# Intra-chunk score computation of the HGRN branch rewritten from full 128-wide products to 32-position windows, with new masks and staging tiles

A Trainium2 kernel in Tile, reviewed for correctness before it was run.

## The reference

~~~python
import jax, jax.numpy as jnp
from jax import lax
import numpy as np
D_MODEL = 1024
BATCH = 1
SEQ = 512
DEPTH = 1
N_META = 16
HGRN_DK = 128
HGRN_HEADS = D_MODEL // HGRN_DK
HGRN_DV = D_MODEL // HGRN_HEADS
HGRN_WIDTH = HGRN_HEADS * HGRN_DK
CHUNK = 64
POOL_WINDOWS = (2, 4, 8, 16)
POOL_GROUPS = len(POOL_WINDOWS)
POOL_GROUP_DIM = 128
POOL_WIDTH = POOL_GROUPS * POOL_GROUP_DIM
D_FF = -(-8 * D_MODEL // (3 * 256)) * 256
EPS = 1e-6
SPLIT_SIZES = (HGRN_WIDTH, HGRN_WIDTH, HGRN_HEADS * HGRN_DV, HGRN_HEADS * HGRN_DV,
               POOL_WIDTH, D_MODEL, D_MODEL)
SPLIT_POINTS = tuple(int(v) for v in np.cumsum(SPLIT_SIZES)[:-1])
IN_WIDTH = int(sum(SPLIT_SIZES))
kernel_name = "hgrn2_pool_gated_hybrid"
def rmsnorm(x, g):
    xf = x.astype(jnp.float32)
    y = xf * lax.rsqrt(jnp.mean(xf * xf, axis=-1, keepdims=True) + EPS)
    return (y * g.astype(jnp.float32)).astype(x.dtype)
def hgrn2_chunked(q, k, v, log_f):
    B, L, H, DK = q.shape
    DV = v.shape[-1]
    nc = L // CHUNK
    def to_chunks(t):
        return t.reshape(B, nc, CHUNK, H, t.shape[-1]).transpose(1, 0, 3, 2, 4)
    qc, kc, vc, gc = to_chunks(q), to_chunks(k), to_chunks(v), to_chunks(log_f)
    causal = jnp.tril(jnp.ones((CHUNK, CHUNK), dtype=bool))[None, None, :, :, None]
    def step(S, inp):
        qi, ki, vi, gi = inp
        b = jnp.cumsum(gi, axis=2)
        b_last = b[:, :, -1:, :]
        o_inter = jnp.einsum('bhtd,bhde->bhte', qi * jnp.exp(b), S)
        diff = b[:, :, :, None, :] - b[:, :, None, :, :]
        decay = jnp.exp(jnp.where(causal, diff, -jnp.inf))
        scores = jnp.einsum('bhtd,bhsd,bhtsd->bhts', qi, ki, decay)
        o_intra = jnp.einsum('bhts,bhse->bhte', scores, vi)
        S_new = (jnp.exp(b_last)[:, :, 0, :, None] * S
                 + jnp.einsum('bhsd,bhse->bhde', ki * jnp.exp(b_last - b), vi))
        return S_new, o_inter + o_intra
    S0 = jnp.zeros((B, H, DK, DV), dtype=jnp.float32)
    _, o = lax.scan(step, S0, (qc, kc, vc, gc))
    return o.transpose(1, 0, 3, 2, 4).reshape(B, L, H, DV)
def causal_multiscale_pool(u):
    B, L, _ = u.shape
    uf = u.astype(jnp.float32).reshape(B, L, POOL_GROUPS, POOL_GROUP_DIM)
    cs = jnp.cumsum(uf, axis=1)
    pos = jnp.arange(1, L + 1, dtype=jnp.float32)
    outs = []
    for gi, w in enumerate(POOL_WINDOWS):
        c = cs[:, :, gi]
        shifted = jnp.pad(c, ((0, 0), (w, 0), (0, 0)))[:, :L]
        cnt = jnp.minimum(pos, float(w))[None, :, None]
        outs.append((c - shifted) / cnt - uf[:, :, gi])
    return jnp.stack(outs, axis=2)
def setup_inputs(seed: int = 0) -> dict:
    key = jax.random.key(seed)
    ks = jax.random.split(key, 17)
    f32 = jnp.float32
    def w(k, shape, fan_in):
        return jax.random.normal(k, shape, f32) * (fan_in ** -0.5)
    def gain(k, shape):
        return 1.0 + 0.02 * jax.random.normal(k, shape, f32)
    return {
        "x": jax.random.normal(ks[0], (BATCH, SEQ, D_MODEL), f32),
        "meta_tokens": jax.random.normal(ks[1], (N_META, D_MODEL), f32),
        "norm_mix_g": gain(ks[2], (DEPTH, D_MODEL)),
        "w_in": w(ks[3], (DEPTH, D_MODEL, IN_WIDTH), D_MODEL),
        "lb_raw": 0.5 * jax.random.normal(ks[4], (DEPTH + 1, HGRN_WIDTH), f32),
        "hgrn_norm_g": gain(ks[5], (DEPTH, HGRN_DV)),
        "pool_w": w(ks[6], (DEPTH, POOL_GROUPS, POOL_GROUP_DIM, POOL_GROUP_DIM), POOL_GROUP_DIM),
        "pool_scale": gain(ks[7], (DEPTH, POOL_WIDTH)),
        "w_branch_a": w(ks[8], (DEPTH, HGRN_HEADS * HGRN_DV, D_MODEL), HGRN_HEADS * HGRN_DV),
        "w_branch_b": w(ks[9], (DEPTH, POOL_WIDTH, D_MODEL), POOL_WIDTH),
        "w_out": w(ks[10], (DEPTH, D_MODEL, D_MODEL), D_MODEL),
        "norm_ffn_g": gain(ks[11], (DEPTH, D_MODEL)),
        "w_ffn_gate": w(ks[12], (DEPTH, D_MODEL, D_FF), D_MODEL),
        "w_ffn_up": w(ks[13], (DEPTH, D_MODEL, D_FF), D_MODEL),
        "w_ffn_down": w(ks[14], (DEPTH, D_FF, D_MODEL), D_FF),
        "norm_final_g": gain(ks[15], (D_MODEL,)),
    }
def reference(x, meta_tokens, norm_mix_g, w_in, lb_raw, hgrn_norm_g, pool_w, pool_scale,
              w_branch_a, w_branch_b, w_out, norm_ffn_g, w_ffn_gate, w_ffn_up, w_ffn_down,
              norm_final_g):
    f32 = jnp.float32
    B = x.shape[0]
    meta = jnp.broadcast_to(meta_tokens[None].astype(x.dtype), (B, N_META, D_MODEL))
    h = jnp.concatenate([meta, x], axis=1)
    L = h.shape[1]
    pad = CHUNK - N_META
    lb_all = jnp.cumsum(jax.nn.softmax(lb_raw.astype(f32), axis=0), axis=0)
    def front_pad_heads(t):
        return jnp.pad(t, ((0, 0), (pad, 0), (0, 0))).reshape(B, pad + L, HGRN_HEADS, -1)
    for l in range(DEPTH):
        n = rmsnorm(h, norm_mix_g[l])
        proj = n @ w_in[l]
        zq, zf, zi, zog, zpool, zga, zgb = jnp.split(proj, SPLIT_POINTS, axis=-1)
        lb = lb_all[l]
        q = jax.nn.silu(zq.astype(f32))
        f = lb + (1.0 - lb) * jax.nn.sigmoid(zf.astype(f32))
        k = 1.0 - f
        log_f = jnp.log(f)
        v = zi.astype(f32)
        o = hgrn2_chunked(front_pad_heads(q), front_pad_heads(k),
                          front_pad_heads(v), front_pad_heads(log_f))[:, pad:]
        o = rmsnorm(o, hgrn_norm_g[l]).reshape(B, L, HGRN_HEADS * HGRN_DV)
        y_a = (o * jax.nn.silu(zog.astype(f32))).astype(h.dtype)
        pooled = causal_multiscale_pool(zpool)
        y_b = jnp.einsum('blgc,gcd->blgd', pooled, pool_w[l].astype(f32)).reshape(B, L, POOL_WIDTH)
        y_b = (y_b * pool_scale[l].astype(f32)).astype(h.dtype)
        merged = (jax.nn.sigmoid(zga) * (y_a @ w_branch_a[l])
                  + jax.nn.sigmoid(zgb) * (y_b @ w_branch_b[l]))
        h = h + merged @ w_out[l]
        n2 = rmsnorm(h, norm_ffn_g[l])
        h = h + (jax.nn.silu(n2 @ w_ffn_gate[l]) * (n2 @ w_ffn_up[l])) @ w_ffn_down[l]
    return rmsnorm(h, norm_final_g)[:, N_META:]
_drawn_inputs = setup_inputs
def setup_inputs(seed=0):
    import zlib
    import numpy as np
    out = dict(_drawn_inputs(seed))
    spreads = {}
    factors = {'meta_tokens': 2.872,
     'norm_mix_g': 4.128,
     'lb_raw': 3.059,
     'hgrn_norm_g': 23.577,
     'pool_scale': 22.086,
     'norm_ffn_g': 15.952,
     'norm_final_g': 8.171}
    for name, (base, spread) in spreads.items():
        noise = np.random.default_rng([zlib.crc32(name.encode()), seed]).standard_normal(out[name].shape)
        drawn = base * np.exp(spread * noise) if base else spread * noise
        out[name] = __import__('jax').numpy.asarray(drawn.astype(out[name].dtype))
    for name, factor in factors.items():
        out[name] = (out[name] * factor).astype(out[name].dtype)
    return out
~~~

## The kernel before

This version passed the check below.

~~~python
from contextlib import ExitStack
import concourse.bass as bass
import concourse.tile as tile
from concourse import mybir
from concourse.masks import make_identity
from concourse._compat import with_exitstack
F32 = mybir.dt.float32
F32R = mybir.dt.float32r
I32 = mybir.dt.int32
AF = mybir.ActivationFunctionType
ALU = mybir.AluOpType
AX = mybir.AxisListType
P = 128
D = 1024
T = 512
NM = 16
TT = T + NM
KT = D // P
NH = 8
NG = 4
NC = T // P
POOL = 512
DFF = 2816
NF = DFF // P
EPS = 1e-6
O_Q, O_F, O_I, O_OG, O_P, O_GA, O_GB = 0, 1024, 2048, 3072, 4096, 4608, 5632
def f32(ap):
    return ap.bitcast(F32)
@with_exitstack
def hybrid_layer(ctx: ExitStack, tc: tile.TileContext, x, meta_tokens, norm_mix_g, w_in, lb_raw,
                 hgrn_norm_g, pool_w, pool_scale, w_branch_a, w_branch_b, w_out, norm_ffn_g,
                 w_ffn_gate, w_ffn_up, w_ffn_down, norm_final_g, out):
    nc = tc.nc
    cst = ctx.enter_context(tc.tile_pool(name="cst", bufs=1))
    wp = ctx.enter_context(tc.tile_pool(name="wp", bufs=3))
    big = ctx.enter_context(tc.tile_pool(name="big", bufs=1))
    g4 = ctx.enter_context(tc.tile_pool(name="g4", bufs=22))
    sm = ctx.enter_context(tc.tile_pool(name="sm", bufs=2))
    psm = ctx.enter_context(tc.tile_pool(name="psm", bufs=5, space=bass.MemoryType.PSUM))
    psh = ctx.enter_context(tc.tile_pool(name="psh", bufs=3, space=bass.MemoryType.PSUM))
    w_in = w_in[0]
    w_branch_a, w_branch_b, w_out = w_branch_a[0], w_branch_b[0], w_out[0]
    w_ffn_gate, w_ffn_up, w_ffn_down = w_ffn_gate[0], w_ffn_up[0], w_ffn_down[0]
    def g4t(name, dt=F32, shape=(P, 1024)):
        return g4.tile(list(shape), dt, tag="g4", name=name)
    def t5(name, cols=T):
        return sm.tile([P, TT], F32, tag="t5", name=name, bufs=8)[:, 0:cols]
    def bank(pool, name):
        return pool.tile([P, 512], F32, tag=pool.name, name=name)
    xt = []
    for c in range(NC):
        t = g4t(f"x{c}")
        xt.append(t)
    xm = g4t("xm")
    gmb = g4t("gmb")
    prow = cst.tile([32, P], F32, name="prow")
    pw = cst.tile([P, 4, P], F32, name="pw")
    def load_x(c):
        nc.sync.dma_start(xt[c], x[0, c * P:(c + 1) * P, :])
    ident = cst.tile([P, P], F32, name="ident")
    make_identity(nc, ident)
    mhalf = cst.tile([P, 4], F32, name="mhalf")
    nc.gpsimd.memset(mhalf, -0.5)
    mask = cst.tile([P, 7, 64], F32, name="mask")
    maski = mask.bitcast(I32)
    def keep(m, nb, h, step, lo, hi):
        m = m.rearrange("p (b h) -> p b h", h=h)
        nc.gpsimd.affine_select(out=m, in_=m, compare_op=ALU.is_ge, fill=0.0, base=-lo,
                                pattern=[[-step, nb], [0, h]], channel_multiplier=1)
        nc.gpsimd.affine_select(out=m, in_=m, compare_op=ALU.is_ge, fill=0.0, base=hi,
                                pattern=[[step, nb], [0, h]], channel_multiplier=-1)
    def make_masks():
        nc.gpsimd.memset(mask, 1.0)
        keep(mask[:, 0, :], 64, 1, 2, 0, 0)
        keep(mask[:, 1, :], 64, 1, 2, 0, 0)
        keep(mask[:, 2, :], 64, 1, 2, 1, 1)
        for li, h in enumerate((2, 4, 8, 16)):
            keep(mask[:, 3 + li, :], 64 // h, h, 2 * h, 0, h - 1)
    class Weights:
        def __init__(self):
            self.src, self.raw, self.parts, self.used = [], [], [], 0
        def add(self, src, kt, cols):
            self.src.append((src, kt, cols))
        def load(self, n):
            while len(self.raw) < min(n, len(self.src)):
                i = len(self.raw)
                src, kt, cols = self.src[i]
                raw = wp.tile([P, kt, cols], F32, tag="wr", name=f"wr{i}")
                nc.sync.dma_start(raw, src.rearrange("(k p) c -> p k c", p=P))
                self.raw.append(raw)
        def split(self, n):
            n = min(n, len(self.src))
            self.load(n)
            while len(self.parts) < n:
                self.high()
                self.low()
        def high(self):
            i = len(self.parts)
            _, kt, cols = self.src[i]
            h = wp.tile([P, kt, cols], F32R, tag="wh", name=f"wh{i}")
            nc.scalar.copy(out=h, in_=self.raw[i])
            self.parts.append([h])
        def low(self, eng=nc.vector):
            i = len(self.parts) - 1
            _, kt, cols = self.src[i]
            l = wp.tile([P, kt, cols], F32R, tag="wl", name=f"wl{i}")
            eng.tensor_sub(l, self.raw[i], f32(self.parts[i][0]))
            self.parts[i].append(l)
        def get(self, ahead=1):
            i = self.used
            self.used += 1
            self.split(i + 1 + ahead)
            self.load(i + 3 + ahead)
            return self.parts[i]
    W = Weights()
    def add_rows(w, rows, c0, cols, kn):
        for r in range(0, rows, kn * P):
            W.add(w[r:r + kn * P, c0:c0 + cols], kn, cols)
    def mm3(ps, sh, sl, mh, ml, first=True, last=True):
        nc.tensor.matmul(ps, sh, mh, start=first, stop=False)
        nc.tensor.matmul(ps, sh, ml, start=False, stop=False)
        nc.tensor.matmul(ps, sl, mh, start=False, stop=last)
    def rstd_of(ss, n, dim, name, rows=P):
        r = sm.tile([P, 4], F32, tag="rstd", name=name, bufs=6)
        nc.gpsimd.tensor_scalar(out=r[:rows, :n], in0=ss[:rows], scalar1=1.0 / dim, scalar2=EPS,
                                op0=ALU.mult, op1=ALU.add)
        nc.gpsimd.tensor_tensor(out=r[:rows, :n], in0=r[:rows, :n], in1=mhalf[:rows, :n], op=ALU.pow)
        return r
    def add_branch_b(j):
        add_rows(w_in, D, O_GB + j * 256, 256, 4)
        add_rows(w_branch_b, POOL, j * 256, 256, 4)
    def add_group(g):
        for o in (O_F, O_I, O_Q):
            add_rows(w_in, D, o + g * 256, 256, 4)
    add_group(0)
    for j in range(2):
        add_rows(w_in, D, O_P + j * 256, 256, 4)
    add_group(1)
    add_branch_b(0)
    add_branch_b(1)
    add_group(2)
    add_branch_b(2)
    add_group(3)
    add_branch_b(3)
    for j in range(4):
        add_rows(w_in, D, O_OG + j * 256, 256, 4)
    for j in range(4):
        add_rows(w_in, D, O_GA + j * 256, 256, 4)
        add_rows(w_branch_a, D, j * 256, 256, 4)
    for half in range(2):
        add_rows(w_out, D, half * 512, 512, 2)
    for j in range(NF // 2):
        add_rows(w_ffn_gate, D, j * 256, 256, 4)
        add_rows(w_ffn_up, D, j * 256, 256, 4)
    for half in range(2):
        add_rows(w_ffn_down, DFF, half * 512, 512, 2)
    nTh = big.tile([P, KT, TT], F32R, tag="bigA", name="nTh")
    nTl = big.tile([P, KT, TT], F32R, tag="bigB", name="nTl")
    def squares(src, rows, name):
        sq = g4t(f"sq_{name}")
        ss = sm.tile([P, 1], F32, tag="ss", name=f"ss_{name}", bufs=4)
        nc.scalar.activation(sq[:rows], src[:rows], AF.Square, accum_out=ss[:rows])
        return rstd_of(ss, 1, D, f"r_{name}", rows)
    def scale_rows(src, r, rows, gb, name):
        n = g4t(f"n_{name}")
        for q in range(2):
            qs = slice(q * 512, (q + 1) * 512)
            nc.vector.scalar_tensor_tensor(out=n[:rows, qs], in0=src[:rows, qs], scalar=r[:rows, 0:1],
                                           in1=gb[:rows, qs], op0=ALU.mult, op1=ALU.mult)
        return n
    def norm_rows(src, rows, gb, name):
        return scale_rows(src, squares(src, rows, name), rows, gb, name)
    def transposes(n, rows, name, q, pool=psh):
        ps = bank(pool, f"tp_{name}{q}")
        for j in range(4):
            k = 4 * q + j
            nc.tensor.transpose(ps[:, j * P:j * P + rows], n[:rows, k * P:(k + 1) * P],
                                ident[:rows, :rows])
        return ps.rearrange("p (k t) -> p k t", t=P)[:, :, :rows]
    def high_part(v, rows, th, col, q):
        nc.scalar.copy(out=th[:, 4 * q:4 * q + 4, col:col + rows], in_=v)
    def low_part(v, rows, th, tl, col, q):
        nc.vector.tensor_sub(tl[:, 4 * q:4 * q + 4, col:col + rows], v,
                             f32(th[:, 4 * q:4 * q + 4, col:col + rows]))
    def to_feature_major(n, rows, th, tl, col, name):
        for q in range(2):
            v = transposes(n, rows, name, q)
            high_part(v, rows, th, col, q)
            low_part(v, rows, th, tl, col, q)
    load_x(0)
    nc.sync.dma_start(gmb, norm_mix_g[0].partition_broadcast(P))
    load_x(1)
    W.load(1)
    nc.sync.dma_start(prow[0:16], lb_raw.rearrange("l (h p) -> (l h) p", p=P))
    nc.sync.dma_start(prow[16:20], pool_scale.rearrange("l (h p) -> (l h) p", p=P))
    nc.sync.dma_start(prow[20:21], hgrn_norm_g)
    nc.sync.dma_start(prow[21:29], norm_mix_g.rearrange("l (h p) -> (l h) p", p=P))
    load_x(2)
    W.load(2)
    nc.sync.dma_start(xm[:NM], meta_tokens)
    load_x(3)
    W.load(3)
    nc.sync.dma_start(pw, pool_w[0].rearrange("g c d -> c g d"))
    par = cst.tile([P, 29], F32, name="par")
    lmx = cst.tile([P, 8], F32, name="lmx")
    le = cst.tile([P, 16], F32, name="le")
    lb = cst.tile([P, 8], F32, name="lb")
    oml = cst.tile([P, 8], F32, name="oml")
    pscale = par[:, 16:20]
    hgain = par[:, 20:21]
    def load_parameters():
        pps = bank(psm, "pps")
        nc.tensor.transpose(pps[:, 0:29], prow[0:29, :], ident[0:29, 0:29])
        nc.vector.tensor_copy(par, pps[:, 0:29])
    def parameters():
        nc.vector.tensor_tensor(lmx, par[:, 0:8], par[:, 8:16], ALU.max)
        nc.vector.tensor_sub(le[:, 0:8], par[:, 0:8], lmx)
        nc.vector.tensor_sub(le[:, 8:16], par[:, 8:16], lmx)
        nc.scalar.activation(le, le, AF.Exp)
        nc.vector.tensor_add(oml, le[:, 0:8], le[:, 8:16])
        nc.vector.reciprocal(oml, oml)
        nc.vector.tensor_mul(lb, le[:, 0:8], oml)
        nc.vector.tensor_scalar(out=oml, in0=lb, scalar1=-1.0, scalar2=1.0, op0=ALU.mult, op1=ALU.add)
    NT = lambda k: (nTh[:, k, :], nTl[:, k, :])
    def pair(hs, ls):
        def f(k):
            ts = slice((k % 2) * T, (k % 2 + 1) * T)
            return hs[k // 2][:, ts], ls[k // 2][:, ts]
        return f
    def product(name, mov, nk, done, cuts=((0, T),)):
        pss = [[bank(psm, f"pj_{name}{j}{i}")[:, 0:b - a] for i, (a, b) in enumerate(cuts)] for j in range(2)]
        for k0 in range(0, nk, 4):
            wh, wl = W.get()
            for j in range(2):
                js = slice(j * P, (j + 1) * P)
                for k in range(4):
                    mh, ml = mov(k0 + k)
                    for ps, (a, b) in zip(pss[j], cuts):
                        mm3(ps, wh[:, k, js], wl[:, k, js], mh[:, a:b], ml[:, a:b],
                            k0 + k == 0, k0 + k == nk - 1)
                    yield
                if k0 + 4 == nk:
                    done(j, pss[j])
    CUT = 256
    METAS = ((0, CUT), (CUT, TT))
    oT = [None] * NG
    grp = [None] * NG
    def load_group(g, first=False):
        F, kk, qq = g4t(f"F{g}"), g4t(f"k{g}"), g4t(f"q{g}")
        Fm = sm.tile([P, 2, NM], F32, tag="Fm", name=f"Fm{g}")
        km = sm.tile([P, 2, NM], F32, tag="km", name=f"km{g}")
        vt = big.tile([P, D], F32, tag=f"tok{g}", name=f"v{g}")
        vm = sm.tile([NM, 2 * P], F32, tag="vm", name=f"vm{g}")
        grp[g] = F, kk, qq, Fm, km, vt, vm
        def f_done(hh, ps):
            hd = 2 * g + hh
            p0, p1 = ps
            fv = F[:, hh * T:(hh + 1) * T]
            nc.scalar.activation(fv[:, 0:CUT], p0, AF.Sigmoid)
            nc.scalar.activation(fv[:, CUT:T], p1[:, 0:T - CUT], AF.Sigmoid)
            nc.scalar.activation(Fm[:, hh, :], p1[:, T - CUT:TT - CUT], AF.Sigmoid)
            for t, o in ((fv, kk[:, hh * T:(hh + 1) * T]), (Fm[:, hh, :], km[:, hh, :])):
                nc.vector.tensor_scalar(out=t, in0=t, scalar1=oml[:, hd:hd + 1],
                                        scalar2=lb[:, hd:hd + 1], op0=ALU.mult, op1=ALU.add)
                nc.vector.tensor_scalar(out=o, in0=t, scalar1=-1.0, scalar2=1.0,
                                        op0=ALU.mult, op1=ALU.add)
        if first:
            yield from first_product(f_done)
        else:
            yield from product(f"f{g}", NT, KT, f_done, METAS)
        vT = []
        def v_done(hh, ps):
            t = t5(f"vT{g}{hh}", TT)
            nc.scalar.copy(out=t[:, 0:CUT], in_=ps[0])
            nc.scalar.copy(out=t[:, CUT:TT], in_=ps[1])
            vT.append(t)
        yield from product(f"v{g}", NT, KT, v_done, METAS)
        def q_done(hh, ps):
            sg = t5(f"sgq{g}{hh}")
            nc.scalar.activation(sg, ps[0], AF.Sigmoid)
            nc.vector.tensor_mul(qq[:, hh * T:(hh + 1) * T], ps[0], sg)
        for i, _ in enumerate(product(f"q{g}", NT, KT, q_done)):
            yield
            if i in (4, 5):
                pt = bank(psh, f"pvt{g}{i}")
                for c2 in range(2):
                    for hh in range(2):
                        c = 2 * (i - 4) + c2
                        nc.tensor.transpose(pt[:, c2 * 256 + hh * P:c2 * 256 + (hh + 1) * P],
                                            vT[hh][:, c * P:(c + 1) * P], ident)
                nc.scalar.copy(out=vt[:, (i - 4) * 512:(i - 3) * 512], in_=pt)
            elif i == 6:
                pt = bank(psh, f"pvm{g}")
                for hh in range(2):
                    nc.tensor.transpose(pt[:NM, hh * P:(hh + 1) * P], vT[hh][:, T:TT], ident)
                nc.vector.tensor_copy(vm, pt[:NM, 0:2 * P])
    def first_product(done):
        pss = [[bank(psm, f"pj_f0{j}{i}")[:, 0:b - a] for i, (a, b) in enumerate(METAS)] for j in range(2)]
        order = {mybir.EngineType.PE, mybir.EngineType.Activation, mybir.EngineType.DVE, mybir.EngineType.Pool}
        mk = tc.manual_schedule(engines=order)
        mk.__enter__()
        warm = bank(psh, "warm")
        for i in range(30):
            nc.tensor.transpose(warm[:, 0:P], ident, ident)
        def hl(v, rows, col, q):
            high_part(v, rows, nTh, col, q)
            low_part(v, rows, nTh, nTl, col, q)
        def part(i, b, passes=range(3)):
            a, e = METAS[i]
            h, l = W.parts[b]
            for p in passes:
                for j in range(2):
                    js = slice(j * P, (j + 1) * P)
                    for k in range(4):
                        mh, ml = NT(4 * b + k)
                        nc.tensor.matmul(pss[j][i], (h, l, h)[p][:, k, js], (mh, mh, ml)[p][:, a:e],
                                         start=b == 0 and p == 0 and k == 0, stop=b == 1 and p == 2 and k == 3)
        r0 = squares(xt[0], P, "x0")
        r1 = squares(xt[1], P, "x1")
        n0 = scale_rows(xt[0], r0, P, gmb, "x0")
        v00 = transposes(n0, P, "x0", 0)
        v01 = transposes(n0, P, "x0", 1)
        high_part(v00, P, nTh, 0, 0)
        high_part(v01, P, nTh, 0, 1)
        n1 = scale_rows(xt[1], r1, P, gmb, "x1")
        low_part(v00, P, nTh, nTl, 0, 0)
        low_part(v01, P, nTh, nTl, 0, 1)
        W.high()
        W.low(nc.gpsimd)
        hl(transposes(n1, P, "x1", 0), P, P, 0)
        hl(transposes(n1, P, "x1", 1), P, P, 1)
        r2 = squares(xt[2], P, "x2")
        load_parameters()
        part(0, 0)
        W.high()
        W.low()
        n2_ = scale_rows(xt[2], r2, P, gmb, "x2")
        r3 = squares(xt[3], P, "x3")
        rm = squares(xm, NM, "m")
        part(0, 1, (0, 1))
        n3 = scale_rows(xt[3], r3, P, gmb, "x3")
        nm_ = g4t("n_m")
        nc.vector.tensor_scalar(out=nm_[:NM], in0=xm[:NM], scalar1=rm[:NM, 0:1], scalar2=None, op0=ALU.mult)
        v20 = transposes(n2_, P, "x2", 0)
        v21 = transposes(n2_, P, "x2", 1)
        high_part(v20, P, nTh, 2 * P, 0)
        high_part(v21, P, nTh, 2 * P, 1)
        part(0, 1, (2,))
        mt = g4t("mt")[:, 0:KT * NM].rearrange("p (k t) -> p k t", t=NM)
        tm = bank(psh, "tp_m").rearrange("p (k t) -> p k t", t=NM)[:, 0:KT, :]
        for k in range(KT):
            nc.tensor.transpose(tm[:, k, :], nm_[:NM, k * P:(k + 1) * P], ident[:NM, :NM])
        nc.vector.tensor_tensor(mt, tm, par[:, 21:29].unsqueeze(2).to_broadcast([P, KT, NM]), ALU.mult)
        nc.scalar.copy(out=nTh[:, :, T:TT], in_=mt)
        low_part(v20, P, nTh, nTl, 2 * P, 0)
        low_part(v21, P, nTh, nTl, 2 * P, 1)
        hl(transposes(n3, P, "x3", 0), P, 3 * P, 0)
        hl(transposes(n3, P, "x3", 1), P, 3 * P, 1)
        nc.vector.tensor_sub(nTl[:, :, T:TT], mt, f32(nTh[:, :, T:TT]))
        parameters()
        W.high()
        W.low()
        part(1, 0)
        part(1, 1)
        W.used = 2
        W.load(5)
        for j in range(2):
            done(j, pss[j])
        make_masks()
        mk.__exit__(None, None, None)
        yield
    def halves(ap, h):
        v = ap.rearrange("p (b two h) -> p b two h", two=2, h=h)
        return v[:, :, 0, :], v[:, :, 1, :]
    def totals(t, h, n, out):
        a, b = halves(t, 1)
        nc.vector.tensor_mul(out, a[:, :, 0], b[:, :, 0])
    def widen(t, h, k, q=None):
        a, b = halves(t, 1)
        if q is not None:
            q1 = halves(q, h)[1]
            nc.vector.tensor_tensor(q1, q1, a.to_broadcast(list(q1.shape)), ALU.mult)
        k0 = halves(k, h)[0]
        nc.vector.tensor_tensor(k0, k0, b.to_broadcast(list(k0.shape)), ALU.mult)
    def hgrn(g):
        F, kk, qq, Fm, km, vt, vm = grp[g]
        scT, Q, tt = g4t(f"scT{g}"), g4t(f"Q{g}"), g4t(f"tt{g}")
        tot = {1: F}
        off = 0
        for h in (2, 4, 8, 16, 32, 64, 128):
            tot[h] = tt[:, off:off + 1024 // h]
            off += 1024 // h
        nc.vector.tensor_mul(Q, qq, F)
        M1, M2 = g4t(f"M1{g}").rearrange("p (i c) -> p i c", c=P), g4t(f"M2{g}").rearrange("p (i c) -> p i c", c=P)
        qe, qo = halves(qq, 1)
        per = lambda ap: ap.rearrange("p (i b) h -> p i b h", i=8)
        nc.scalar.copy(out=M1[:, :, 0:64], in_=per(qe)[:, :, :, 0])
        nc.scalar.copy(out=M1[:, :, 64:P], in_=per(halves(Q, 1)[1])[:, :, :, 0])
        nc.scalar.copy(out=M2[:, :, 0:64], in_=per(qo)[:, :, :, 0])
        totals(F, 1, 1024, tot[2])
        kmf = km.rearrange("p a m -> p (a m)")
        tm = Fm.rearrange("p a m -> p (a m)")
        for h in (1, 2, 4, 8):
            widen(tm, h, kmf)
            if h < 8:
                t2 = sm.tile([P, 16 // h], F32, tag="tm", name=f"tm{g}_{h}")
                totals(tm, h, 32 // h, t2)
                tm = t2
        yield
        sc4 = scT.rearrange("p (i c) -> p i c", c=P)
        for h in (1, 2, 4, 8, 16, 32, 64):
            Mx = {1: M1, 2: M2}.get(h)
            if Mx is not None:
                pss = [bank(psh, f"psc{g}_{h}{i}") for i in range(2)]
                for i in range(8):
                    nc.tensor.matmul(pss[i // 4][:, (i % 4) * P:(i % 4 + 1) * P], kk[:, i * P:(i + 1) * P],
                                     Mx[:, i, :], start=True, stop=True)
            elif h <= 16:
                ps = bank(psh, f"psc{g}_{h}")
                q1 = halves(Q, h)[1].rearrange("p (i b) h -> p i b h", i=8)
                for i in range(8):
                    nc.tensor.matmul(ps[:, i * 64:(i + 1) * 64], kk[:, i * P:(i + 1) * P], q1[:, i],
                                     start=True, stop=True)
            else:
                ps = bank(psh, f"psc{g}_{h}")
                for i in range(8):
                    for b in range(0, P, 2 * h):
                        o = i * P + b
                        nc.tensor.matmul(ps[b:b + h, i * h:(i + 1) * h], kk[:, o:o + h],
                                         Q[:, o + h:o + 2 * h], start=True, stop=True)
            if h == 4:
                pk = bank(psh, f"pkm{g}")
                for hh in range(2):
                    nc.tensor.transpose(pk[:NM, hh * P:(hh + 1) * P], km[:, hh, :], ident)
                kmT = sm.tile([NM, 2 * P], F32, tag="kmT", name=f"kmT{g}", bufs=1)
                nc.vector.tensor_copy(kmT, pk[:NM, 0:2 * P])
            if h == 16:
                pS = bank(psh, f"pS{g}")
                for hh in range(2):
                    hs = slice(hh * P, (hh + 1) * P)
                    nc.tensor.matmul(pS[:, hs], kmT[:, hs], vm[:, hs], start=True, stop=True)
                S = sm.tile([P, 2 * P], F32, tag="S", name=f"S{g}_0", bufs=5)
                nc.vector.tensor_copy(S, pS[:, 0:2 * P])
                Ss = [S]
            widen(tot[h], h, kk, Q)
            if h > 1:
                totals(tot[h], h, 1024 // h, tot[2 * h])
            if h == 1:
                nc.scalar.copy(out=M2[:, :, 64:P].rearrange("p i (b h) -> p i b h", h=2), in_=per(halves(Q, 2)[1]))
                for i in range(2):
                    nc.vector.tensor_tensor(
                        sc4[:, 4 * i:4 * i + 4, :].rearrange("p i (b two) -> p i two b", two=2),
                        pss[i].rearrange("p (i two b) -> p i two b", i=4, two=2),
                        mask[:, 0:2, :].unsqueeze(1).to_broadcast([P, 4, 2, 64]), ALU.mult)
            elif h == 2:
                for i in range(2):
                    o = sc4[:, 4 * i:4 * i + 4, :]
                    v = pss[i].rearrange("p (i two b) -> p i two b", i=4, two=2)
                    nc.vector.copy_predicated(
                        o.rearrange("p i (b two) -> p i b two", two=2)[:, :, :, 1],
                        maski[:, 2, :].unsqueeze(1).to_broadcast([P, 4, 64]), v[:, :, 0, :])
                    nc.vector.copy_predicated(
                        o.rearrange("p i (b two h) -> p i b two h", two=2, h=2)[:, :, :, 1, :],
                        maski[:, 3, :].rearrange("p (b h) -> p b h", h=2).unsqueeze(1).to_broadcast([P, 4, 32, 2]),
                        v[:, :, 1, :].rearrange("p i (b h) -> p i b h", h=2))
            elif h <= 16:
                li = {4: 4, 8: 5, 16: 6}[h]
                nc.vector.copy_predicated(
                    sc4.rearrange("p i (b two h) -> p i b two h", two=2, h=h)[:, :, :, 1, :],
                    maski[:, li, :].rearrange("p (b h) -> p b h", h=h).unsqueeze(1).to_broadcast([P, 8, 64 // h, h]),
                    ps.rearrange("p (i b h) -> p i b h", i=8, h=h))
            else:
                for b in range(0, P, 2 * h):
                    nc.scalar.copy(out=sc4[b:b + h, :, b + h:b + 2 * h],
                                   in_=ps[b:b + h, 0:8 * h].rearrange("p (i c) -> p i c", i=8))
            yield
        khT = g4t(f"khT{g}")
        pt = [bank(psh, f"pkt{g}_{i}") for i in range(2)]
        for c in range(3):
            for hh in range(2):
                nc.tensor.transpose(pt[c // 2][:, (c % 2) * 256 + hh * P:(c % 2) * 256 + (hh + 1) * P],
                                    kk[:, hh * T + c * P:hh * T + (c + 1) * P], ident)
        nc.scalar.copy(out=khT[:, 0:512], in_=pt[0])
        nc.scalar.copy(out=khT[:, 512:768], in_=pt[1][:, 0:256])
        yield
        pU = [bank(psh, f"pU{g}_{i}") for i in range(2)]
        for c in range(3):
            for hh in range(2):
                nc.tensor.matmul(pU[c // 2][:, (c % 2) * 256 + hh * P:(c % 2) * 256 + (hh + 1) * P],
                                 khT[:, c * 256 + hh * P:c * 256 + (hh + 1) * P],
                                 vt[:, c * 256 + hh * P:c * 256 + (hh + 1) * P], start=True, stop=True)
        for c in range(3):
            S2 = sm.tile([P, 2 * P], F32, tag="S", name=f"S{g}_{c + 1}", bufs=5)
            for hh in range(2):
                hs = slice(hh * P, (hh + 1) * P)
                e = hh * 4 + c
                nc.vector.scalar_tensor_tensor(
                    out=S2[:, hs], in0=Ss[c][:, hs], scalar=tot[128][:, e:e + 1],
                    in1=pU[c // 2][:, (c % 2) * 256 + hh * P:(c % 2) * 256 + (hh + 1) * P],
                    op0=ALU.mult, op1=ALU.add)
            Ss.append(S2)
        yield
        on = g4t(f"on{g}")
        for cp in range(2):
            po = bank(psh, f"po{g}_{cp}")
            for c2 in range(2):
                c = 2 * cp + c2
                for hh in range(2):
                    dst = po[:, c2 * 256 + hh * P:c2 * 256 + (hh + 1) * P]
                    ts = slice(hh * T + c * P, hh * T + (c + 1) * P)
                    nc.tensor.matmul(dst, Q[:, ts], Ss[c][:, hh * P:(hh + 1) * P], start=True, stop=False)
                    nc.tensor.matmul(dst, scT[:, ts], vt[:, c * 256 + hh * P:c * 256 + (hh + 1) * P],
                                     start=False, stop=True)
            sq = t5(f"osq{g}_{cp}")
            nc.scalar.activation(sq, po, AF.Square)
            ss = sm.tile([P, 4], F32, tag="oss", name=f"oss{g}_{cp}")
            nc.vector.reduce_sum(ss, sq.rearrange("p (i e) -> p i e", e=P), axis=AX.X)
            r = rstd_of(ss, 4, P, f"or{g}_{cp}")
            nc.vector.tensor_tensor(on[:, cp * 512:(cp + 1) * 512].rearrange("p (i e) -> p i e", e=P),
                                    po.rearrange("p (i e) -> p i e", e=P),
                                    r[:, 0:4].unsqueeze(2).to_broadcast([P, 4, P]), ALU.mult)
        yield
        og = g4t(f"oT{g}")
        for hh in range(2):
            pt = bank(psh, f"pot{g}_{hh}")
            for c in range(4):
                nc.tensor.transpose(pt[:, c * P:(c + 1) * P], on[:, c * 256 + hh * P:c * 256 + (hh + 1) * P], ident)
            nc.scalar.activation(og[:, hh * T:(hh + 1) * T], pt, AF.Copy, scale=hgain)
        oT[g] = og
    ybh, ybl, mB = [None] * 2, [None] * 2, [None] * 4
    pls = [None] * 4
    def pool_sums(i):
        def p_done(j, ps):
            g = 2 * i + j
            win = 2 << g
            p0, p1 = ps
            u = t5(f"u{g}", TT)
            nc.scalar.copy(out=u[:, NM:NM + CUT], in_=p0)
            nc.scalar.copy(out=u[:, NM + CUT:TT], in_=p1[:, 0:T - CUT])
            nc.scalar.copy(out=u[:, 0:NM], in_=p1[:, T - CUT:TT - CUT])
            s, lo = u, 0
            for e in range(g + 1):
                st = 1 << e
                lo2 = lo + st if e < g else NM
                s2 = t5(f"us{g}_{e}", TT)
                nc.vector.tensor_add(s2[:, lo2:TT], s[:, lo2:TT], s[:, lo2 - st:TT - st])
                s, lo = s2, lo2
            pl = t5(f"pl{g}")
            nc.vector.scalar_tensor_tensor(out=pl, in0=s[:, NM:TT], scalar=1.0 / win, in1=u[:, NM:TT],
                                           op0=ALU.mult, op1=ALU.subtract)
            pls[g] = pl
        yield from product(f"p{i}", NT, KT, p_done, METAS)
    def pool_mix(i):
        ybh[i], ybl[i] = g4t(f"ybh{i}", F32R), g4t(f"ybl{i}", F32R)
        for j in range(2):
            g = 2 * i + j
            py = bank(psm, f"py{g}")
            nc.tensor.matmul(py, pw[:, g, :], pls[g], start=True, stop=True)
            yh = ybh[i][:, j * T:(j + 1) * T]
            nc.scalar.activation(yh, py, AF.Copy, scale=pscale[:, g:g + 1])
            nc.vector.scalar_tensor_tensor(out=ybl[i][:, j * T:(j + 1) * T], in0=py,
                                           scalar=pscale[:, g:g + 1], in1=f32(yh),
                                           op0=ALU.mult, op1=ALU.subtract)
            yield
    def gates(name):
        sgs = []
        def done(i, ps):
            sg = t5(f"sg{name}{i}")
            nc.scalar.activation(sg, ps[0], AF.Sigmoid)
            sgs.append(sg)
        return sgs, done
    def branch_b(j):
        sgs, done = gates(f"b{j}")
        yield from product(f"gb{j}", NT, KT, done)
        mB[j] = g4t(f"mB{j}")
        yield from product(f"b{j}", pair(ybh, ybl), 4, lambda i, ps: nc.vector.tensor_mul(
            mB[j][:, i * T:(i + 1) * T], ps[0], sgs[i]))
    yah, yal = [None] * 4, [None] * 4
    def gate_a(j):
        yah[j], yal[j] = g4t(f"yah{j}", F32R), g4t(f"yal{j}", F32R)
        def done(i, ps):
            sg, ya = t5(f"sgo{j}{i}"), t5(f"ya{j}{i}")
            ts = slice(i * T, (i + 1) * T)
            nc.scalar.activation(sg, ps[0], AF.Sigmoid)
            nc.vector.tensor_mul(ya, ps[0], sg)
            nc.vector.tensor_mul(ya, ya, oT[j][:, ts])
            nc.scalar.copy(out=yah[j][:, ts], in_=ya)
            nc.vector.tensor_sub(yal[j][:, ts], ya, f32(yah[j][:, ts]))
        yield from product(f"og{j}", NT, KT, done)
    def chain(*gens):
        for s in gens:
            yield from s
    def run(gen):
        for _ in gen:
            pass
    def weave(a, b, n):
        for _ in a:
            for _ in range(n):
                next(b, None)
        run(b)
    run(load_group(0, True))
    weave(hgrn(0), chain(pool_sums(0), pool_sums(1), pool_mix(0), load_group(1)), 7)
    weave(hgrn(1), chain(pool_mix(1), branch_b(0), branch_b(1), load_group(2)), 9)
    weave(hgrn(2), chain(branch_b(2), load_group(3)), 6)
    weave(hgrn(3), chain(branch_b(3), gate_a(0), gate_a(1), gate_a(2)), 6)
    run(gate_a(3))
    mh, ml = [None] * 4, [None] * 4
    def merge(j):
        sgs, done = gates(f"a{j}")
        yield from product(f"ga{j}", NT, KT, done)
        mh[j], ml[j] = g4t(f"mh{j}", F32R), g4t(f"ml{j}", F32R)
        def a_done(i, ps):
            ts = slice(i * T, (i + 1) * T)
            m = t5(f"m{j}{i}")
            nc.vector.tensor_mul(m, ps[0], sgs[i])
            nc.vector.tensor_add(m, m, mB[j][:, ts])
            nc.scalar.copy(out=mh[j][:, ts], in_=m)
            nc.vector.tensor_sub(ml[j][:, ts], m, f32(mh[j][:, ts]))
        yield from product(f"a{j}", pair(yah, yal), KT, a_done)
    for j in range(4):
        run(merge(j))
    def token_major(nk, st, evac, name, together=3, cut=False):
        nb = nk // 2
        for half in range(2):
            halved = cut and half == 1
            ps = [bank(psm, f"p{name}{half}_{c}") for c in range(NC)]
            p2 = bank(psh, f"p{name}_h") if halved else None
            def part(c, b, w, ends=None):
                if ends is None and halved and c == NC - 1:
                    part(c, b, w, (0, 256))
                    part(c, b, w, (256, 512))
                    return
                a, e = ends or (0, 512)
                pt = (p2 if a > 0 else ps[c])[:, 0:e - a]
                for k in range(2):
                    kk = 2 * b + k
                    sh, sl = st(kk)
                    cs = slice(c * P, (c + 1) * P)
                    first, last = kk == 0, kk == nk - 1
                    nc.tensor.matmul(pt, sh[:, cs], w[0][:, k, a:e], start=first, stop=False)
                    nc.tensor.matmul(pt, sh[:, cs], w[1][:, k, a:e], start=False, stop=False)
                    nc.tensor.matmul(pt, sl[:, cs], w[0][:, k, a:e], start=False, stop=last)
            nl = together if half == 1 else 1
            for b in range(nb - nl):
                w = W.get()
                for c in range(NC):
                    part(c, b, w)
            ws = [W.get(min(1, nl - 1 - i)) for i in range(nl)]
            for c in range(NC):
                if halved and c == NC - 1:
                    for a, pt in ((0, ps[c]), (256, p2)):
                        for i in range(nl):
                            part(c, nb - nl + i, ws[i], (a, a + 256))
                        evac(half, c, pt, a, a + 256)
                    break
                for i in range(nl):
                    part(c, nb - nl + i, ws[i])
                evac(half, c, ps[c])
    h1, xr = [], []
    for c in range(NC):
        t = g4t(f"xr{c}")
        nc.sync.dma_start(t, x[0, c * P:(c + 1) * P, :])
        xr.append(t)
        h1.append(big.tile([P, D], F32, tag=f"tok{c}", name=f"h1_{c}"))
    gfb = g4t("gfb")
    nc.sync.dma_start(gfb, norm_ffn_g[0].partition_broadcast(P))
    n2h = big.tile([P, KT, TT], F32R, tag="bigA", name="n2h")
    n2l = big.tile([P, KT, TT], F32R, tag="bigB", name="n2l")
    n2 = [None] * NC
    def ev_out(half, c, ps):
        hs = slice(half * 512, (half + 1) * 512)
        nc.vector.tensor_add(h1[c][:, hs], ps, xr[c][:, hs])
        if half == 1:
            n2[c] = norm_rows(h1[c], P, gfb, f"h{c}")
            if c > 0:
                to_feature_major(n2[c - 1], P, n2h, n2l, (c - 1) * P, f"h{c - 1}")
    token_major(KT, pair(mh, ml), ev_out, "o")
    N2 = lambda k: (n2h[:, k, :], n2l[:, k, :])
    hidh, hidl = [], []
    for j in range(NF // 2):
        sgs = []
        def g_done(i, ps):
            sg = t5(f"sf{j}{i}")
            nc.scalar.activation(sg, ps[0], AF.Silu)
            sgs.append(sg)
        if j == 0:
            ws = [W.get(1 - i) for i in range(2)]
            pss = [bank(psm, f"pj_fg0{i}") for i in range(2)]
            for a in (0, 256):
                if a:
                    to_feature_major(n2[3], P, n2h, n2l, 3 * P, "h3")
                for i in range(2):
                    for k in range(KT):
                        w, cs = ws[k // 4], slice(i * P, (i + 1) * P)
                        mv, lv = N2(k)
                        mm3(pss[i][:, a:a + 256], w[0][:, k % 4, cs], w[1][:, k % 4, cs],
                            mv[:, a:a + 256], lv[:, a:a + 256], k == 0, k == KT - 1)
            for i in range(2):
                g_done(i, [pss[i]])
        else:
            run(product(f"fg{j}", N2, KT, g_done))
        hidh.append(g4t(f"hidh{j}", F32R))
        hidl.append(g4t(f"hidl{j}", F32R))
        def u_done(i, ps):
            ts = slice(i * T, (i + 1) * T)
            hv = t5(f"hv{j}{i}")
            nc.vector.tensor_mul(hv, ps[0], sgs[i])
            nc.scalar.copy(out=hidh[j][:, ts], in_=hv)
            nc.vector.tensor_sub(hidl[j][:, ts], hv, f32(hidh[j][:, ts]))
        run(product(f"fu{j}", N2, KT, u_done))
    gnb = big.tile([P, D], F32, tag="bigA", name="gnb")
    nc.sync.dma_start(gnb, norm_final_g.partition_broadcast(P))
    fss = [cst.tile([P, 3], F32, name=f"fss{c}") for c in range(NC)]
    def finish(c, i):
        ss = sm.tile([P, 1], F32, tag="ss", name=f"fs{c}", bufs=4)
        nc.vector.tensor_add(ss, fss[c][:, 0:1], fss[c][:, i:i + 1])
        r = rstd_of(ss, 1, D, f"fr{c}")
        for q in range(2):
            qs = slice(q * 512, (q + 1) * 512)
            if q == 0 and c == NC - 1:
                nc.scalar.activation(h1[c][:, qs], h1[c][:, qs], AF.Copy, scale=r[:, 0:1])
            else:
                nc.vector.scalar_tensor_tensor(out=h1[c][:, qs], in0=h1[c][:, qs], scalar=r[:, 0:1],
                                               in1=gnb[:, qs], op0=ALU.mult, op1=ALU.mult)
            nc.sync.dma_start(out[0, c * P:(c + 1) * P, qs], h1[c][:, qs])
    def ev_down(half, c, ps, a=0, e=512):
        hs = slice(half * 512 + a, half * 512 + e)
        nc.vector.tensor_add(h1[c][:, hs], ps[:, 0:e - a], h1[c][:, hs])
        sq = t5(f"fsq{half}{c}{a}", e - a)
        i = 0 if half == 0 else 1 if a == 0 else 2
        nc.scalar.activation(sq, h1[c][:, hs], AF.Square, accum_out=fss[c][:, i:i + 1])
        if half == 0:
            if c == NC - 1:
                nc.vector.tensor_mul(h1[c][:, 0:512], h1[c][:, 0:512], gnb[:, 0:512])
        elif c < NC - 2:
            finish(c, 1)
        elif c == NC - 1 and a == 0:
            finish(c - 1, 1)
            nc.vector.tensor_add(fss[c][:, 0:1], fss[c][:, 0:1], fss[c][:, 1:2])
        elif c == NC - 1:
            finish(c, 2)
    token_major(NF, pair(hidh, hidl), ev_down, "d", cut=True)
_INS = ['x', 'meta_tokens', 'norm_mix_g', 'w_in', 'lb_raw', 'hgrn_norm_g', 'pool_w', 'pool_scale',
        'w_branch_a', 'w_branch_b', 'w_out', 'norm_ffn_g', 'w_ffn_gate', 'w_ffn_up', 'w_ffn_down',
        'norm_final_g']
_OUTS = [((1, 512, 1024), 'float32')]
def kernel(**inputs):
    import numpy as _np
    import concourse.bacc as _bacc
    import concourse.tile as _tile
    from concourse import mybir as _mybir
    from concourse.bass_utils import run_bass_kernel_spmd as _run
    nc = _bacc.Bacc("TRN2", target_bir_lowering=False, num_devices=1)
    arrays, args = {}, []
    for name in _INS:
        a = _np.ascontiguousarray(inputs[name])
        arrays[f"in_{name}_dram"] = a
        args.append(nc.dram_tensor(f"in_{name}_dram", a.shape, _mybir.dt.from_np(a.dtype), kind="ExternalInput").ap())
    for i, (shape, dtype) in enumerate(_OUTS):
        dt = _mybir.dt.from_np(_np.dtype(dtype))
        args.append(nc.dram_tensor(f"out_{i}_dram", shape, dt, kind="ExternalOutput").ap())
    with _tile.TileContext(nc) as tc:
        hybrid_layer(tc, *args)
    r = _run(nc, [arrays], core_ids=[0])
    got = tuple(r.results[0][f"out_{i}_dram"] for i in range(len(_OUTS)))
    return got[0]
~~~

## The change

The change shrinks the small-scale work of the gated recurrence. For block sizes 1 to 16, each query only meets keys inside its own 32-position window, so the 128-row products per chunk become products of at most 32 rows placed at partitions 0, 32, 64 and 96 of one PSUM bank. The even diagonal comes from an elementwise product `E` summed over features by a `ones` matmul. The odd diagonal and its neighbour come from the raw odd queries at level 2. Results collect in a compact `dS` tile under six window-local masks, and four copies place `dS` on the diagonal of a zeroed `scT`.

~~~diff
--- before.py
+++ after.py
@@ -60,23 +60,23 @@
     ident = cst.tile([P, P], F32, name="ident")
     make_identity(nc, ident)
     mhalf = cst.tile([P, 4], F32, name="mhalf")
     nc.gpsimd.memset(mhalf, -0.5)
-    mask = cst.tile([P, 7, 64], F32, name="mask")
+    mask = cst.tile([P, 6, 16], F32, name="mask")
+    ones = cst.tile([P, 32], F32, name="ones")
+    nc.vector.memset(ones, 1.0)
     maski = mask.bitcast(I32)
-    def keep(m, nb, h, step, lo, hi):
-        m = m.rearrange("p (b h) -> p b h", h=h)
-        nc.gpsimd.affine_select(out=m, in_=m, compare_op=ALU.is_ge, fill=0.0, base=-lo,
-                                pattern=[[-step, nb], [0, h]], channel_multiplier=1)
-        nc.gpsimd.affine_select(out=m, in_=m, compare_op=ALU.is_ge, fill=0.0, base=hi,
-                                pattern=[[step, nb], [0, h]], channel_multiplier=-1)
     def make_masks():
-        nc.gpsimd.memset(mask, 1.0)
-        keep(mask[:, 0, :], 64, 1, 2, 0, 0)
-        keep(mask[:, 1, :], 64, 1, 2, 0, 0)
-        keep(mask[:, 2, :], 64, 1, 2, 1, 1)
-        for li, h in enumerate((2, 4, 8, 16)):
-            keep(mask[:, 3 + li, :], 64 // h, h, 2 * h, 0, h - 1)
+        for m, (h, step, hi) in enumerate(((1, 2, 0), (1, 2, 1), (2, 4, 1), (4, 8, 3), (8, 16, 7), (16, 32, 15))):
+            wide = sm.tile([P, 4, 16], F32, tag="mw", name=f"mw{m}", bufs=1)
+            nc.gpsimd.memset(wide, 1.0)
+            v = wide.rearrange("p c (b h) -> p c b h", h=h)
+            for op_lo in (True, False):
+                nc.gpsimd.affine_select(out=v, in_=v, compare_op=ALU.is_ge, fill=0.0, base=0 if op_lo else hi,
+                                        pattern=[[-32, 4], [-step, 16 // h], [0, h]] if op_lo else
+                                        [[32, 4], [step, 16 // h], [0, h]],
+                                        channel_multiplier=1 if op_lo else -1)
+            nc.vector.reduce_sum(mask[:, m, :], wide.rearrange("p c b -> p b c"), axis=AX.X)
     class Weights:
         def __init__(self):
             self.src, self.raw, self.parts, self.used = [], [], [], 0
         def add(self, src, kt, cols):
@@ -390,14 +390,15 @@
         for h in (2, 4, 8, 16, 32, 64, 128):
             tot[h] = tt[:, off:off + 1024 // h]
             off += 1024 // h
         nc.vector.tensor_mul(Q, qq, F)
-        M1, M2 = g4t(f"M1{g}").rearrange("p (i c) -> p i c", c=P), g4t(f"M2{g}").rearrange("p (i c) -> p i c", c=P)
+        M2 = g4t(f"M2{g}").rearrange("p (w c) -> p w c", c=32)
+        dS = t5(f"dS{g}", 256).rearrange("p (i c) -> p i c", c=32)
+        E = t5(f"E{g}")
         qe, qo = halves(qq, 1)
-        per = lambda ap: ap.rearrange("p (i b) h -> p i b h", i=8)
-        nc.scalar.copy(out=M1[:, :, 0:64], in_=per(qe)[:, :, :, 0])
-        nc.scalar.copy(out=M1[:, :, 64:P], in_=per(halves(Q, 1)[1])[:, :, :, 0])
-        nc.scalar.copy(out=M2[:, :, 0:64], in_=per(qo)[:, :, :, 0])
+        ke = halves(kk, 1)[0]
+        nc.vector.tensor_mul(E, qe[:, :, 0], ke[:, :, 0])
+        nc.scalar.copy(out=M2[:, :, 0:16], in_=qo[:, :, 0].rearrange("p (w b) -> p w b", b=16))
         totals(F, 1, 1024, tot[2])
         kmf = km.rearrange("p a m -> p (a m)")
         tm = Fm.rearrange("p a m -> p (a m)")
         for h in (1, 2, 4, 8):
@@ -407,23 +408,27 @@
                 totals(tm, h, 32 // h, t2)
                 tm = t2
         yield
         sc4 = scT.rearrange("p (i c) -> p i c", c=P)
+        nc.gpsimd.memset(scT, 0.0)
+        wins = [(i, c) for i in range(8) for c in range(4)]
+        def masked(m, h):
+            return maski[:, m, :].rearrange("p (b h) -> p b h", h=h).unsqueeze(1).to_broadcast([P, 8, 16 // h, h])
         for h in (1, 2, 4, 8, 16, 32, 64):
-            Mx = {1: M1, 2: M2}.get(h)
-            if Mx is not None:
-                pss = [bank(psh, f"psc{g}_{h}{i}") for i in range(2)]
-                for i in range(8):
-                    nc.tensor.matmul(pss[i // 4][:, (i % 4) * P:(i % 4 + 1) * P], kk[:, i * P:(i + 1) * P],
-                                     Mx[:, i, :], start=True, stop=True)
+            ps = bank(psh, f"psc{g}_{h}")
+            if h == 1:
+                for c in range(4):
+                    nc.tensor.matmul(ps[32 * c:32 * c + 32, 0:P], ones, E.rearrange(
+                        "p (i w b) -> p i w b", i=8, w=4)[:, :, c, :], start=True, stop=True)
             elif h <= 16:
-                ps = bank(psh, f"psc{g}_{h}")
-                q1 = halves(Q, h)[1].rearrange("p (i b) h -> p i b h", i=8)
-                for i in range(8):
-                    nc.tensor.matmul(ps[:, i * 64:(i + 1) * 64], kk[:, i * P:(i + 1) * P], q1[:, i],
+                n = 32 if h == 2 else 16
+                lo = 16 if h == 16 else 32
+                for i, c in wins:
+                    o = (4 * i + c) * 32
+                    mv = M2[:, 4 * i + c, :] if h == 2 else halves(Q[:, o:o + 32], h)[1]
+                    nc.tensor.matmul(ps[32 * c:32 * c + lo, i * n:(i + 1) * n], kk[:, o:o + lo], mv,
                                      start=True, stop=True)
             else:
-                ps = bank(psh, f"psc{g}_{h}")
                 for i in range(8):
                     for b in range(0, P, 2 * h):
                         o = i * P + b
                         nc.tensor.matmul(ps[b:b + h, i * h:(i + 1) * h], kk[:, o:o + h],
@@ -445,31 +450,25 @@
             widen(tot[h], h, kk, Q)
             if h > 1:
                 totals(tot[h], h, 1024 // h, tot[2 * h])
             if h == 1:
-                nc.scalar.copy(out=M2[:, :, 64:P].rearrange("p i (b h) -> p i b h", h=2), in_=per(halves(Q, 2)[1]))
-                for i in range(2):
-                    nc.vector.tensor_tensor(
-                        sc4[:, 4 * i:4 * i + 4, :].rearrange("p i (b two) -> p i two b", two=2),
-                        pss[i].rearrange("p (i two b) -> p i two b", i=4, two=2),
-                        mask[:, 0:2, :].unsqueeze(1).to_broadcast([P, 4, 2, 64]), ALU.mult)
-            elif h == 2:
-                for i in range(2):
-                    o = sc4[:, 4 * i:4 * i + 4, :]
-                    v = pss[i].rearrange("p (i two b) -> p i two b", i=4, two=2)
-                    nc.vector.copy_predicated(
-                        o.rearrange("p i (b two) -> p i b two", two=2)[:, :, :, 1],
-                        maski[:, 2, :].unsqueeze(1).to_broadcast([P, 4, 64]), v[:, :, 0, :])
-                    nc.vector.copy_predicated(
-                        o.rearrange("p i (b two h) -> p i b two h", two=2, h=2)[:, :, :, 1, :],
-                        maski[:, 3, :].rearrange("p (b h) -> p b h", h=2).unsqueeze(1).to_broadcast([P, 4, 32, 2]),
-                        v[:, :, 1, :].rearrange("p i (b h) -> p i b h", h=2))
+                nc.scalar.copy(out=M2[:, :, 16:32].rearrange("p w (b h) -> p w b h", h=2),
+                               in_=halves(Q, 2)[1].rearrange("p (w b) h -> p w b h", b=8))
+                nc.vector.tensor_tensor(dS[:, :, 0:32:2], ps[:, 0:P].rearrange("p (i b) -> p i b", i=8),
+                                        mask[:, 0, :].unsqueeze(1).to_broadcast([P, 8, 16]), ALU.mult)
             elif h <= 16:
-                li = {4: 4, 8: 5, 16: 6}[h]
+                v = ps[:, 0:256 if h == 2 else P].rearrange("p (i c) -> p i c", i=8)
+                if h == 2:
+                    nc.vector.tensor_tensor(dS[:, :, 1:32:2], v[:, :, 0:16],
+                                            mask[:, 1, :].unsqueeze(1).to_broadcast([P, 8, 16]), ALU.mult)
+                    v = v[:, :, 16:32]
                 nc.vector.copy_predicated(
-                    sc4.rearrange("p i (b two h) -> p i b two h", two=2, h=h)[:, :, :, 1, :],
-                    maski[:, li, :].rearrange("p (b h) -> p b h", h=h).unsqueeze(1).to_broadcast([P, 8, 64 // h, h]),
-                    ps.rearrange("p (i b h) -> p i b h", i=8, h=h))
+                    dS.rearrange("p i (b two h) -> p i b two h", two=2, h=h)[:, :, :, 1, :],
+                    masked({2: 2, 4: 3, 8: 4, 16: 5}[h], h), v.rearrange("p i (b h) -> p i b h", h=h))
+                if h == 16:
+                    for c in range(4):
+                        nc.scalar.copy(out=sc4[32 * c:32 * c + 32, :, 32 * c:32 * c + 32],
+                                       in_=dS[32 * c:32 * c + 32])
             else:
                 for b in range(0, P, 2 * h):
                     nc.scalar.copy(out=sc4[b:b + h, :, b + h:b + 2 * h],
                                    in_=ps[b:b + h, 0:8 * h].rearrange("p (i c) -> p i c", i=8))
~~~

## The check

The check is the build for the chip, then a run in the instruction-level simulator with its race detector on. The run must end, and the outputs must be finite and agree with the reference within bounds. The ways it can end:

A. it passes
B. a data race: two accesses to the same memory (SBUF, PSUM or DRAM) that nothing orders, a PSUM bank conflict among them
C. a semaphore race: a wait that different increments can meet, or an increment or clear that is not ordered with a wait and can change what the wait sees
D. deadlock or hang: instructions wait on each other for ever, whether the build finds the cycle, the simulator stops, or the run times out
E. NaN or inf turns up in an output or on the way
F. wrong values: finite, but they differ from the reference by more than the check allows
G. a read of memory that was never written or still holds another tile's data, or an access out of bounds
H. the build refuses the kernel: no space, an operand or instruction that the hardware rules do not allow, or a check of the builder such as low-precision accumulation
I. the chip stops the program with an error

## The review, before the run

**PSUM bank `ps`, written by PE and read by VectorE.** This is the riskiest area, because the matmuls now write parts of the partition range.

- h=1: four matmuls of `ones` (M=32) write `ps[32c:32c+32, 0:P]`. All 128 partitions × 128 columns are covered, and the reader takes `ps[:, 0:P]`. Safe.
- h=2: `lo` = 32 and `n` = 32, so 32 matmuls cover 128 × 256. The reader takes `ps[:, 0:256]`. Safe.
- h=4 and h=8: `lo` = 32 and `n` = 16 cover 128 × 128. Safe.
- h=16: `lo = 16 if h == 16 else 32` makes each output `ps[32 * c:32 * c + lo, ...]` only 16 rows high. Partitions 0–15, 32–47, 64–79 and 96–111 are written. Partitions 16–31, 48–63, 80–95 and 112–127 are not.

The h=16 reader is the common one: `v = ps[:, 0:256 if h == 2 else P]`, passed to `copy_predicated` as data over all 128 partitions. Half of what it reads was not written under this tile.

Mask 5 `(16, 32, 15)` is zero on those rows, so the values would not reach `dS`. The operand still covers them. `psh` has three slots, and each has been through several tiles by then (`warm`, the `tp_` transposes, `pvt`). Those bytes therefore hold an earlier tile's data. The Trainium skill's PSUM page says a matmul leaves data on the inactive partitions of a quadrant untouched, so nothing refreshes them.

The old code wrote `ps[:, i*64:(i+1)*64]` on all partitions at this level. At h=32 and h=64 it reads only `ps[b:b + h, ...]`, which is written. This is a new kind of read.

**Masks.** The kept condition is 0 ≤ p − 32c − step·b ≤ hi. The largest step·b + hi is 31 (h=1, hi=1), so only c = p//32 matches and the sum over c is 0 or 1. Safe. `mw` has one slot: Pool's next memset waits for the previous DVE `reduce_sum`, which waits only on earlier Pool work. There is no cycle.

**Algebra.**
- `E` uses `ke` before `widen`, giving the even diagonal.
- After `widen` at h=1, even `kk` carries the following F and odd `kk` is untouched. Raw odd q at h=2 therefore gives both s=t−1 and s=t, which mask 1 keeps.
- `M2[:, :, 16:32]` is copied after that `widen`, as level 2 needs.
- Window index `4 * i + c` matches `o = (4 * i + c) * 32`.

**`dS` and `scT`.** Even columns are written at h=1 and odd ones at h=2, before any predicated copy. `scT` is memset, then the diagonal windows and the h=32 and h=64 blocks are filled. Every entry the output matmul reads is defined.

**`t5` slots (8).** `E` lives from the prelude to h=1, and `dS` from h=1 to h=16. The worst point is the first weave, at step 33 of the second generator: `pl0`, `pl1`, `pl2`, `u`, two running sums and `dS` make 7. Later weaves hold fewer. No slot deadlock.

**`g4` and `psh`.** `M1` is gone, and each level up to h=2 takes one bank instead of two. Pressure falls.

**Build rules.** Output starts of 32 and 96 are new; only 0 and 64 were used before. The Trainium skill's TensorE page allows column tiles at 0/32/64/96. Three-dimensional moving operands against 2-D outputs were already in use. The step slices `0:32:2` and `1:32:2` both give 16 columns. Each VectorE instruction has at most one PSUM tensor input.

**Ordering and numerics.** Tile orders every pair here, since all operands are tiles, and everything stays fp32. No race and no accuracy loss found.

**Least trust:** the h=16 `copy_predicated` reading `ps[:, 0:P]` after 16-row matmuls.

A 0.14, B 0.02, C 0.01, D 0.03, E 0.02, F 0.03, G 0.65, H 0.09, I 0.01
Forecast: G

## The result

The version read memory that it had not written, or went out of bounds.

~~~text
RuntimeError: Attempt to read data for psum tensor psc0_16_1093 (id: 44) accessed memory that's potentially conflicting with
  - psc0_1_718 (line 49, id: 29)
~~~

## The repair

A later version passed the same check. Against the failing version:

~~~diff
--- before.py
+++ after.py
@@ -61,12 +61,12 @@
     make_identity(nc, ident)
     mhalf = cst.tile([P, 4], F32, name="mhalf")
     nc.gpsimd.memset(mhalf, -0.5)
-    mask = cst.tile([P, 6, 16], F32, name="mask")
+    mask = cst.tile([P, 5, 16], F32, name="mask")
     ones = cst.tile([P, 32], F32, name="ones")
     nc.vector.memset(ones, 1.0)
     maski = mask.bitcast(I32)
     def make_masks():
-        for m, (h, step, hi) in enumerate(((1, 2, 0), (1, 2, 1), (2, 4, 1), (4, 8, 3), (8, 16, 7), (16, 32, 15))):
+        for m, (h, step, hi) in enumerate(((1, 2, 0), (1, 2, 1), (2, 4, 1), (4, 8, 3), (8, 16, 7))):
             wide = sm.tile([P, 4, 16], F32, tag="mw", name=f"mw{m}", bufs=1)
             nc.gpsimd.memset(wide, 1.0)
             v = wide.rearrange("p c (b h) -> p c b h", h=h)
@@ -419,13 +419,12 @@
                 for c in range(4):
                     nc.tensor.matmul(ps[32 * c:32 * c + 32, 0:P], ones, E.rearrange(
                         "p (i w b) -> p i w b", i=8, w=4)[:, :, c, :], start=True, stop=True)
-            elif h <= 16:
+            elif h <= 8:
                 n = 32 if h == 2 else 16
-                lo = 16 if h == 16 else 32
                 for i, c in wins:
                     o = (4 * i + c) * 32
                     mv = M2[:, 4 * i + c, :] if h == 2 else halves(Q[:, o:o + 32], h)[1]
-                    nc.tensor.matmul(ps[32 * c:32 * c + lo, i * n:(i + 1) * n], kk[:, o:o + lo], mv,
+                    nc.tensor.matmul(ps[32 * c:32 * c + 32, i * n:(i + 1) * n], kk[:, o:o + 32], mv,
                                      start=True, stop=True)
             else:
                 for i in range(8):
@@ -455,7 +454,7 @@
                                in_=halves(Q, 2)[1].rearrange("p (w b) h -> p w b h", b=8))
                 nc.vector.tensor_tensor(dS[:, :, 0:32:2], ps[:, 0:P].rearrange("p (i b) -> p i b", i=8),
                                         mask[:, 0, :].unsqueeze(1).to_broadcast([P, 8, 16]), ALU.mult)
-            elif h <= 16:
+            elif h <= 8:
                 v = ps[:, 0:256 if h == 2 else P].rearrange("p (i c) -> p i c", i=8)
                 if h == 2:
                     nc.vector.tensor_tensor(dS[:, :, 1:32:2], v[:, :, 0:16],
@@ -463,8 +462,8 @@
                     v = v[:, :, 16:32]
                 nc.vector.copy_predicated(
                     dS.rearrange("p i (b two h) -> p i b two h", two=2, h=h)[:, :, :, 1, :],
-                    masked({2: 2, 4: 3, 8: 4, 16: 5}[h], h), v.rearrange("p i (b h) -> p i b h", h=h))
-                if h == 16:
+                    masked({2: 2, 4: 3, 8: 4}[h], h), v.rearrange("p i (b h) -> p i b h", h=h))
+                if h == 8:
                     for c in range(4):
                         nc.scalar.copy(out=sc4[32 * c:32 * c + 32, :, 32 * c:32 * c + 32],
                                        in_=dS[32 * c:32 * c + 32])
~~~

## Which parts matter

Each of these was run through the same check:

- only the part of the repair at lines 64 to 64 (from `mask = cst.tile([P, 6, 16], F32, name="mask")`) of the failing version: was refused by the build ("IndexError: index 5 for dimension 1 is out of range [0, 5) for [128, 5, 16]. Note bass does not support negative indexing. /   line 593, in run: for _ in gen: /   line 268, in load_group: yield from first_product(f_done)")
- only the part of the repair at lines 69 to 69 (from `for m, (h, step, hi) in enumerate(((1, 2, 0), (1, 2, 1), (2, 4, 1), (4`) of the failing version: read memory that it had not written, or went out of bounds ("RuntimeError: Attempt to read data for sbuf tensor mask_91 (id: 16) accessed memory that's uninitialized")
- only the part of the repair at lines 428 to 428 (from `nc.tensor.matmul(ps[32 * c:32 * c + lo, i * n:(i + 1) * n], kk[:, o:o `) of the failing version: passed the check
- only the part of the repair at lines 458 to 458 (from `elif h <= 16:`) of the failing version: gave wrong values ("output 0 (1, 512, 1024): relative error 9.946e-01 (under 2e-2 is asked for); farthest at (0, 71, 946): 14.464017868041992 for -31.131534576416016")

## Why

**The fault.** At level h=16 the changed code writes half the rows that it then reads.

The write uses `lo = 16 if h == 16 else 32` and `nc.tensor.matmul(ps[32 * c:32 * c + lo, i * n:(i + 1) * n], kk[:, o:o + lo], mv,`. With c from 0 to 3, the 32 matmuls fill partitions 0–15, 32–47, 64–79 and 96–111, over 8 × 16 = 128 columns.

The read takes every partition: `v = ps[:, 0:256 if h == 2 else P].rearrange("p (i c) -> p i c", i=8)`, passed as data to `copy_predicated`. So 64 partitions × 128 columns were never written under this tile. The predicate `masked({2: 2, 4: 3, 8: 4, 16: 5}[h], h)` is zero on those rows, but the operand still covers them, and the simulator checks the read.

**How the message comes about.** In `hgrn(0)` the `psh` tiles up to this point are, in code order, `psc0_1`, `psc0_2`, `psc0_4`, `pkm0`, `psc0_8`, `psc0_16`. The woven generator has advanced 5 × 7 = 35 steps by then and has used only `psm`.

The pool has three slots, so `psc0_16` lands on a used one. Its unwritten bytes belong to an earlier tile, and the tool names `psc0_1`. Of the tiles between, `psc0_2`, `psc0_4` and `psc0_8` each write all 128 partitions of columns 0–127, so, if the tool names the last writer of the bytes, none of them used that slot in between. `pkm0` writes only `pk[:NM, ...]`, which is 16 partitions, so it may have held the slot without replacing rows 16 and up.

**What removes it.** The run of line 428 alone passed. Writing `ps[32 * c:32 * c + 32, ...]` with `kk[:, o:o + 32]` fills all 128 partitions at h=16. The extra rows hold products of unwanted keys, and mask 5 drops them. That is a cure: the read bytes are written, and the outputs agree.

The full repair takes another route. Both `elif h <= 16:` lines become `elif h <= 8:`, so h=16 joins the `else` branch, which writes `ps[b:b + h, i * h:(i + 1) * h]` and reads only `ps[b:b + h, 0:8 * h]`. Reads equal writes there, so this is also a cure. On this route the line 428 edit is only a tidy-up, since `lo` would always be 32.

Line 458 alone took the h=16 evacuation to that branch. No bad read was reported, but the values were wrong. The four copies of `dS` into `sc4` sit under `if h == 16:` inside the branch that h=16 no longer enters, so `dS` never reaches `scT`. Hence the repair's `if h == 8:`.

**Unrelated lines.** Lines 64 and 69 only drop mask 5, which the new route no longer needs. Alone, line 64 is refused with an index error, and line 69 leaves mask 5 unwritten while h=16 still reads it.

**Not settled.** The slot history between `psc0_1` and `psc0_16` is not shown.

## On a chip

Probably only the checker objects. The Trainium skill's PSUM page says bytes that a matmul does not write keep their old data and stay readable by VectorE, and by the code mask 5 is zero on those rows, so the stale values should not be copied into `dS`. This rests on that page and the code; no chip run is shown.

## The review in hindsight

The review was right. The deciding step was to list the rows each level writes and set them against the one shared reader: "Partitions 16–31, 48–63, 80–95 and 112–127 are not", followed by the observation that mask 5 hides the values but "The operand still covers them". It also saw that h=32 and h=64 read only what they write, which is the form the full repair adopts.

One small gap: as examples of tiles the slots had been through it gave `warm`, the `tp_` transposes and `pvt`, which is true but leaves out the latest ones. By h=16 five newer `psh` tiles of the same generator had been through the three slots, and the tool named one of them, `psc0_1`. Listing the `bank(psh, ...)` calls of `hgrn` in order would have shown those five, though not which of them the tool would name. The forecast did not depend on it.

Its other findings of safety fit the run in which line 428 alone was changed and the check passed.

## What to carry to other kernels

When a loop over levels shares one reader, compare the partitions and columns written at every level with the reader's full range, especially where one level gets a smaller output. A zero predicate does not excuse an operand from covering unwritten bytes: this `copy_predicated` was refused although its mask dropped every such row. When a level is moved to another branch, check what else hangs on it in the old branch. Here moving only the evacuation lost the copies under `if h == 16:` and gave wrong values.
